# A change to a kernel

A Trainium2 kernel in raw Bass. Each change is traced through the code before it is run; then its result is given, and at the end why.

## The inputs

From the reference program:

~~~python
D_MODEL = 1024
BATCH = 1
SEQ = 512
DEPTH = 1
DEC_BATCH = 8
DEC_SEQ = 16
PAST_LEN = 512
CHUNK = 64
Q_BLOCK = 128
GDN_HEADS = 4
GDN_DK = 128
GDN_DV = 128
CONV_W = 4
DIFF_HEADS = 4
DIFF_DK = 64
DIFF_DV = 128
ROT_DIM = DIFF_DK // 4
ROPE_THETA = 500000.0
D_FF = 2816
EPS = 1e-6
GDN_QK = GDN_HEADS * GDN_DK
GDN_V = GDN_HEADS * GDN_DV
CONV_CH = 2 * GDN_QK + GDN_V
DIFF_QK = DIFF_HEADS * 2 * DIFF_DK
DIFF_V = DIFF_HEADS * DIFF_DV
MIX_WIDTH = GDN_V + DIFF_V
IN_SPLITS = [CONV_CH,
             CONV_CH + GDN_HEADS,
             CONV_CH + 2 * GDN_HEADS,
             CONV_CH + 2 * GDN_HEADS + GDN_V,
             CONV_CH + 2 * GDN_HEADS + GDN_V + DIFF_QK,
             CONV_CH + 2 * GDN_HEADS + GDN_V + 2 * DIFF_QK]
IN_COLS = IN_SPLITS[-1] + DIFF_V
kernel_name = 'hymba_gdn_diffattn_macaron_stream_step'
_drawn_inputs = setup_inputs
def setup_inputs(seed: int = 0) -> dict:
    key = jax.random.key(seed)
    ks = jax.random.split(key, 32)
    nrm = lambda i, shape, s: jax.random.normal(ks[i], shape, jnp.float32) * s
    dt = jnp.exp(jax.random.uniform(ks[9], (DEPTH, GDN_HEADS), jnp.float32, math.log(1e-3), math.log(1e-1)))
    return {
        'x_prompt': nrm(0, (BATCH, SEQ, D_MODEL), 1.0),
        'x_sample': nrm(1, (DEC_BATCH, DEC_SEQ, D_MODEL), 1.0),
        'cache_k': nrm(2, (DEPTH, DEC_BATCH, PAST_LEN, DIFF_HEADS, 2, DIFF_DK), 1.0),
        'cache_v': nrm(3, (DEPTH, DEC_BATCH, PAST_LEN, DIFF_HEADS, DIFF_DV), 1.0),
        'state_gdn': nrm(4, (DEPTH, DEC_BATCH, GDN_HEADS, GDN_DK, GDN_DV), 1.0),
        'state_conv': nrm(5, (DEPTH, DEC_BATCH, CONV_W - 1, CONV_CH), 1.0),
        'ffn1_norm': 1.0 + nrm(6, (DEPTH, D_MODEL), 0.02),
        'ffn1_w_gu': nrm(7, (DEPTH, D_MODEL, 2 * D_FF), D_MODEL ** -0.5),
        'ffn1_w_down': nrm(8, (DEPTH, D_FF, D_MODEL), D_FF ** -0.5),
        'mix_norm': 1.0 + nrm(10, (DEPTH, D_MODEL), 0.02),
        'w_in': nrm(11, (DEPTH, D_MODEL, IN_COLS), D_MODEL ** -0.5),
        'conv_w': nrm(12, (DEPTH, CONV_W, CONV_CH), CONV_W ** -0.5),
        'a_log': jnp.log(jax.random.uniform(ks[13], (DEPTH, GDN_HEADS), jnp.float32, 1.0, 16.0)),
        'dt_bias': dt + jnp.log(-jnp.expm1(-dt)),
        'gdn_out_norm': 1.0 + nrm(14, (DEPTH, GDN_DV), 0.02),
        'q_norm': 1.0 + nrm(15, (DEPTH, DIFF_DK), 0.02),
        'k_norm': 1.0 + nrm(16, (DEPTH, DIFF_DK), 0.02),
        'lambda_q': nrm(17, (DEPTH, 2, DIFF_DK), 0.1),
        'lambda_k': nrm(18, (DEPTH, 2, DIFF_DK), 0.1),
        'diff_out_norm': 1.0 + nrm(19, (DEPTH, DIFF_DV), 0.02),
        'w_out': nrm(20, (DEPTH, MIX_WIDTH, D_MODEL), MIX_WIDTH ** -0.5),
        'ffn2_norm': 1.0 + nrm(21, (DEPTH, D_MODEL), 0.02),
        'ffn2_w_gu': nrm(22, (DEPTH, D_MODEL, 2 * D_FF), D_MODEL ** -0.5),
        'ffn2_w_down': nrm(23, (DEPTH, D_FF, D_MODEL), D_FF ** -0.5),
    }
def setup_inputs(seed=0):
    import zlib
    import numpy as np
    out = dict(_drawn_inputs(seed))
    spreads = {}
    factors = {'ffn1_norm': 4.52,
     'gdn_out_norm': 8.0,
     'q_norm': 6.048,
     'lambda_q': 2.824,
     'lambda_k': 3.833,
     'diff_out_norm': 6.214,
     'ffn2_norm': 8.0}
    for name, (base, spread) in spreads.items():
        noise = np.random.default_rng([zlib.crc32(name.encode()), seed]).standard_normal(out[name].shape)
        drawn = base * np.exp(spread * noise) if base else spread * noise
        out[name] = __import__('jax').numpy.asarray(drawn.astype(out[name].dtype))
    for name, factor in factors.items():
        out[name] = (out[name] * factor).astype(out[name].dtype)
    return out
~~~

## The kernel

This version passes the check below. Parts that the changes do not touch are left out, as marked.

~~~python
import math
from contextlib import ExitStack
import numpy as np
import concourse.bass as bass
from concourse import mybir
F32 = mybir.dt.float32
F32R = mybir.dt.float32r
ALU = mybir.AluOpType
ACT = mybir.ActivationFunctionType
AX = mybir.AxisListType
P = 128
D = 1024
KT = D // P
PROMPT = 512
STREAMS, STEP = 8, 16
TOK = PROMPT + STREAMS * STEP
TT = TOK // P
FF = 2816
FT = FF // P
HALF = TOK // 2
EPS = 1e-6
BANK = 512
# ... lines 23 to 25 left out
HEADS = 4
DK = 64
MAPS = 2
CONV_T = 12
BA_COL, Z_COL = 1536, 1544
# ... lines 31 to 46 left out
    def put(name, a):
        at, w = CONST[name]
        c[:, at:at + w] = a
    i = np.arange(P)
    row, col = i[:, None], i[None, :]
# ... lines 52 to 73 left out
    def put(self, name, shape, dtype=F32):
        size = 4 * int(np.prod(shape[1:]))
        size = (size + 31) // 32 * 32
        assert self.at + size <= self.end, (name, self.at + size - self.end)
        t = self.nc.alloc_sbuf_tensor_at(name, shape, dtype, offset=self.at)
        self.at += size
        return t
def raw(t):
    return t.bitcast(F32)
def build(nc, io):
    ctx = ExitStack()
    sem = lambda name: ctx.enter_context(nc.semaphore(name))
    with ctx:
# ... lines 87 to 89 left out
        hT_hi = keep.put("hT_hi", [P, KT, TOK], F32R)
        hT_lo = keep.put("hT_lo", [P, KT, TOK], F32R)
# ... lines 92 to 102 left out
        ident = const("ident")
# ... lines 104 to 112 left out
        CH = [(0, 2), (2, 6), (6, 14), (14, 22)]
# ... lines 114 to 130 left out
        psum = [psum_all[:, i, :] for i in range(8)]
# ... lines 132 to 222 left out
        def norm_pe(pe, s, src=lambda t, c: x_norm[:, t % 2, c:c + P], ready=None):
# ... lines 224 to 239 left out
        def ffn_sync(sp, s, w_gu, w_down, before=None):
# ... lines 241 to 243 left out
            def load(j, slot):
                for which in range(2):
                    sp.dma_start(raw_gu[:, slot, which],
                                 gu[:, :, bass.ds(which * FF + j * P, P)]).then_inc(s.w[slot].sem, 16)
# ... lines 248 to 269 left out
            def split(j, slot):
                if slot == 0:
                    pass
                act.wait_ge(*s.w[slot](16 * (j - slot) + 32))
                for which in range(2):
                    nc.scalar.activation(gu_hi[:, slot, which], raw_gu[:, slot, which],
                                         ACT.Copy).then_inc(s.hi.sem, 1)
# ... lines 277 to 323 left out
            def split(j, slot):
                for which in range(2):
                    dve.wait_ge(*s.hi(2 * j + which + 1))
                    nc.vector.tensor_tensor(gu_lo[:, slot, which], raw_gu[:, slot, which],
                                            raw(gu_hi[:, slot, which]), ALU.subtract)\
                        .then_inc(s.lo.sem, 1)
# ... lines 330 to 372 left out
        def three(out, lhs_hi, lhs_lo, rhs_hi, rhs_lo, start, stop):
            nc.tensor.matmul(out, lhs_hi, rhs_hi, start=start, stop=False, skip_group_check=True)
            nc.tensor.matmul(out, lhs_hi, rhs_lo, start=False, stop=False, skip_group_check=True)
            return nc.tensor.matmul(out, lhs_lo, rhs_hi, start=False, stop=stop,
                                    skip_group_check=True)
        def ffn_pe(pe, s):
# ... lines 379 to 397 left out
            def down(half, j, slot, start, stop):
                pe.wait_ge(*s.dlo(2 * (half * FT + j) + 2))
                for t in range(TT):
                    if start and half == 1 and (TT + t) % 8 < TT:
                        pe.wait_ge(*s.res((TT + t) % 8 + 1))
                    tok = slice(t * P, (t + 1) * P)
# ... lines 404 to 421 left out
        sq_rows = [nc.alloc_sbuf_tensor_at(f"sq_rows{i}", [P, BANK], F32, offset=gain_at + 2048 * i)
# ... lines 423 to 427 left out
        qk_gain = small.put("qk_gain", [P, 2, DK])
        lam_in = small.put("lam_in", [P, 2, 2, DK])
        head_par = small.put("head_par", [P, 2, HEADS])
        gates = small.put("gates", [P, 20, TT, HEADS])
        ba = small.put("ba", [P, TT, 8])
        lam = small.put("lam", [P, 8])
        qk_ss = small.put("qk_ss", [P, 2, 3, TT * 8])
# ... lines 435 to 437 left out
        q_tok = mixm.put("q_tok", [P, TT, BANK])
        k_at = mixm.at
        k_tok = mixm.put("k_tok", [P, TT, BANK])
        v_at = mixm.at
        v_tok = mixm.put("v_tok", [P, TT, BANK])
        tok_at = mixm.at
        tok = mixm.put("tok", [P, TT, CONV_T, P])
        c_at = mixm.at
        cT = mixm.put("cT", [P, CONV_T, TOK])
# ... lines 447 to 452 left out
        hist = kb_mem.put("hist", [P, CONV_T, 28])
# ... lines 454 to 462 stand in the diff
        b_hi = dm.put("b_hi", [P, 2, BANK], F32R)
        b_lo = dm.put("b_lo", [P, 2, BANK], F32R)
        g1 = Region(nc, ARENA, h_at)
        H4 = [P, HEADS, P]
        qd, knT, kbT, qnT, kbg, kd, qdT, LT, QKT = (
            g1.put(n, H4) for n in "qd knT kbT qnT kbg kd qdT LT QKT".split())
        g2 = Region(nc, c_at, c_end)
        Rm, nwT, u_sb, S_p = (g2.put(n, H4) for n in "Rm nwT u_sb S_p".split())
# ... lines 471 to 485 left out
        q_bd = a1.put("q_bd", [P, STREAMS, HEADS, 32])
# ... lines 487 to 505 left out
        raw_o1 = wout2.put("raw_o1", [P, KT, BANK])
        mn, on = Norm(1), Norm(2)
# ... lines 508 to 514 stand in the diff
            scaled pooled tr_scaled act_T kbT_ready diff decay_exp decay kk masked ct r0 t0 t0c x_mm
            x_copied level_mm level_upd w_mm nw u_mm u_copied o_mm o_copied S_ready S_stored
# ... lines 517 to 523 left out
        s_gw = [sem(f"group_loaded{i}") for i in range(2)]
# ... lines 525 to 529 left out
        w_in = io["w_in"][0].rearrange("(k p) c -> p k c", p=P)
        w_out = io["w_out"][0].rearrange("(k p) c -> p k c", p=P)
        V = nc.vector
        def link(eng, s, n, ins):
            ins.then_inc(N[s], 1)
            eng.wait_ge(N[s], n)
        def bc(ap, n):
            return ap.unsqueeze(2).broadcast_to([ap.shape[0], ap.shape[1], n])
        def over(ap, n):
            return ap.unsqueeze(1).broadcast_to([ap.shape[0], n, ap.shape[1]])
        def conv_sync(sp):
            rows = conv_rows[:]
# ... lines 542 to 544 left out
            sp.dma_start(rows[24:28, :], io["conv_w"][0]).then_inc(N["conv_rows_loaded"], 16)
            def load(j, slot):
# ... lines 547 to 553 stand in the diff
                             (qk_gain[:, 0, :], io["q_norm"].to_broadcast([P, DK])),
                             (qk_gain[:, 1, :], io["k_norm"].to_broadcast([P, DK])),
                             (lam_in[:, 0], io["lambda_q"].to_broadcast([P, 2, DK])),
# ... lines 557 to 560 left out
                sp.dma_start(dst, src).then_inc(N["params_loaded"], 16)
            sp.dma_start(x_mid[0:PROMPT, :].rearrange("(t p) c -> p t c", p=P), x_tok[:, 0:4, :])\
                .then_inc(N["x_spilled"], 16)
            sp.dma_start(x_mid[PROMPT:TOK, :], x_tok[:, 4, :]).then_inc(N["x_spilled"], 16)
            with sp.Fori(1, CONV_T // 2) as pair:
                j = 2 * pair
# ... lines 567 to 582 stand in the diff
                nc.scalar.activation(cv_hi[:, slot], raw_cv[:, slot], ACT.Copy)\
                    .then_inc(N["conv_hi"], 1)
            def pad(j, slot):
                act.wait_ge(N["conv_product"], j + 1)
                a, b = psum[2 * slot], psum[2 * slot + 1]
                x = xp[:, slot, :]
                for dst, src in ((x[:, 3:3 + HALF], a[:, 0:HALF]),
# ... lines 590 to 592 left out
                    nc.scalar.activation(dst, src, ACT.Copy).then_inc(N["conv_padded"], 1)
# ... lines 594 to 600 left out
            with act.Fori(1, CONV_T // 2) as pair:
                j = 2 * pair
                act.wait_ge(N["conv_product"], j - 1)
# ... lines 604 to 607 left out
                act.wait_ge(N["conv_product"], j)
                split(j + 1, 1)
# ... lines 610 to 621 stand in the diff
            V.memset(xp[:, :, 0:3], 0.0).then_inc(N["pad_zero"], 1)
# ... lines 623 to 626 left out
            def split(j, slot):
                dve.wait_ge(N["conv_hi"], j + 1)
                V.tensor_tensor(cv_lo[:, slot], raw_cv[:, slot], raw(cv_hi[:, slot]), ALU.subtract)\
                    .then_inc(N["conv_lo"], 1)
            def conv(j, slot):
# ... lines 632 to 640 left out
                for i in range(4):
# ... lines 642 to 646 left out
                    else:
                        dve.wait_ge(s, n + 2 + 2 * i)
                        V.scalar_tensor_tensor(yp, x[:, i:i + PROMPT], w, yp, ALU.mult,
                                               ALU.add).then_inc(s, 1)
                        dve.wait_ge(s, n + 3 + 2 * i)
                        V.scalar_tensor_tensor(yq, streams(x)[:, :, i:i + 16], w, yq, ALU.mult,
                                               ALU.add).then_inc(s, 1)
# ... lines 654 to 656 left out
            with dve.Fori(1, CONV_T // 2) as pair:
# ... lines 658 to 660 left out
                conv(j - 1, 1)
# ... lines 662 to 671 stand in the diff
                    .then_inc(N["tail_rows"], 1)
        def conv_pe(pe):
# ... lines 674 to 678 left out
            def product(j, slot):
                for k in range(KT):
                    for part in range(2):
                        t = slice(part * HALF, (part + 1) * HALF)
                        last = three(psum[2 * slot + part][:, 0:HALF], cv_hi[:, slot, k, :],
                                     cv_lo[:, slot, k, :], hT_hi[:, k, t], hT_lo[:, k, t],
                                     k == 0, k == KT - 1)
                last.then_inc(N["conv_product"], 1)
            pe.wait_ge(*mn.lo(2 * TT))
            for slot in range(2):
                pe.wait_ge(N["conv_lo"], slot + 1)
                product(slot, slot)
            with pe.Fori(1, CONV_T // 2) as pair:
                for slot in range(2):
                    j = 2 * pair + slot
# ... lines 694 to 783 stand in the diff
            link(dve, "lam_chain", 4, V.tensor_scalar(lam[:, 5:6], lam[:, 4:5], LAM_INIT, None,
                                                      ALU.add))
# ... lines 786 to 804 stand in the diff
                       for i in range(4)]
# ... lines 806 to 865 stand in the diff
                c[0] += 1
                link(dve, "gate_chain", c[0], ins)
            beta_in, a_in = ba[:, :, 0:4], ba[:, :, 4:8]
            dt = over(head_par[:, 1, :], TT)
# ... lines 870 to 875 stand in the diff
            l(V.tensor_scalar(gt(G_A), gt(G_A), 0.0, None, ALU.max))
# ... lines 877 to 882 stand in the diff
            l(V.tensor_tensor(gt(G_E), gt(G_TOT), gt(G_CUM), ALU.subtract))
# ... lines 884 to 889 stand in the diff
            l(V.tensor_tensor(gt(G_KBG), gt(G_KB), gt(G_EC), ALU.mult))
# ... lines 891 to 896 stand in the diff
                .then_inc(N["gate_act"], 1)
            nc.scalar.activation(head_par[:, 0, :], head_par[:, 0, :], ACT.Exp)\
                .then_inc(N["gate_act"], 1)
# ... lines 900 to 912 stand in the diff
            nc.tensor.matmul(psum[6][:, 0:16], const("cum_p"), g[:, 0:4, :], start=True, stop=True)
            nc.tensor.matmul(psum[6][:, 16:20], const("cum_s"), g[:, 4, :], start=True, stop=True)
# ... lines 915 to 920 stand in the diff
# ... lines 921 to 923 left out
        def gdn_dve(dve, t):
# ... lines 925 to 968 left out
        def gdn_state_dve(dve, t):
# ... lines 970 to 1130 left out
            def load(h):
                if h >= 2:
                    pool.wait_ge(s_ss_out[h % 2], 16 * (h // 2))
                pool.dma_start(S_s[h % 2][:], st[:, h].rearrange("b k v -> k b v"))\
                    .then_inc(s_ss_in[h % 2], 16)
# ... lines 1136 to 1181 left out
        def streams_dve(dve):
# ... lines 1183 to 1199 left out
            for h in range(HEADS):
                S = S_s[h % 2]
# ... lines 1202 to 1213 left out
                for half in range(2):
                    part = S[:, 4 * half:4 * half + 4, :]
# ... lines 1216 to 1237 left out
        def gdn_out_act(act):
# ... lines 1239 to 1241 left out
            for t in range(TT):
                nc.scalar.activation(o_sq[:, t, :].rearrange("p (h d) -> p h d", d=P),
                                     tok[:, t, 0:4, :], ACT.Square).then_inc(N["og_act"], 1)
            act.wait_ge(N["og_chain"], 3)
            nc.scalar.activation(gt(G_D), gt(G_C), ACT.Sqrt).then_inc(N["og_act"], 1)
        def qkT_pe(pe):
            pe.wait_ge(N["group_evac"], 4 * TT)
            pe.wait_ge(N["qk_done"], 4)
            for n in range(2 * TT):
                w, t = n // TT, n % TT
                if n >= 4:
                    pe.wait_ge(N["qkT_copied"], QKC[n - 3])
                for h in range(HEADS):
# ... lines 1255 to 1261 stand in the diff
                w, t = n // TT, n % TT
                act.wait_ge(N["qkT_mm"], n + 1)
                if w == 0 and t == 4:
                    for m in range(MAPS):
                        rows = slice(DK * m, DK * m + DK)
                        nc.scalar.activation(
                            q_bd[rows, :, :, STEP * m:STEP * m + STEP].rearrange(
                                "p b h s -> p h b s"),
                            b4(n % 4)[rows].rearrange("p h (b s) -> p h b s", s=STEP), ACT.Copy)\
                            .then_inc(N["qkT_copied"], 1)
# ... lines 1272 to 1277 stand in the diff
                qt, h = UNITS[u]
# ... lines 1279 to 1281 left out
                for m in range(MAPS):
                    rows = slice(DK * m, DK * m + DK)
# ... lines 1284 to 1317 left out
        def att_dve(dve):
# ... lines 1319 to 1594 left out
        def wout_residual(dve, half, t):
            dve.wait_ge(N["wo_step"], (half + 1) * KT)
            cols = x_tok[:, t, half * BANK:(half + 1) * BANK]
            V.tensor_tensor(cols, psum[(half * TT + t) % 8], cols, ALU.add).then_inc(N["wo_res"], 1)
        def wout_pe(pe):
            pe.wait_ge(*on.lo(2 * TT))
            for n in range(2 * KT):
                half, k = n // KT, n % KT
                pe.wait_ge(N["wo_lo"], n + 1)
                for t in range(TT):
# ... lines 1605 to 1607 left out
                    last = three(psum[(half * TT + t) % 8], hT_hi[:, k, c], hT_lo[:, k, c],
                                 o_hi[:, n % 2], o_lo[:, n % 2], k == 0, k == KT - 1)
                last.then_inc(N["wo_step"], 1)
# ... lines 1611 to 1620 stand in the diff
                    yield from state(eng, t)
            yield from streams(eng)
        def by_turns(attention, delta):
            turn = 0
# ... lines 1625 to 1632 stand in the diff
        block = ctx.enter_context(nc.Block())
        @block.sync
        def _(sp):
# ... lines 1636 to 1639 left out
            sp.dma_start(consts[:], io["consts"]).then_inc(s_const, 16)
            sp.dma_start(gain[:], io["ffn1_norm"].to_broadcast([P, D])).then_inc(s_gain[0], 16)
# ... lines 1642 to 1656 left out
        def _(pool):
            pool.wait_ge(N["tail_rows"], 3)
# ... lines 1659 to 1676 stand in the diff
                if t == 3:
                    pool.wait_ge(N["S_ready"], 17)
# ... lines 1679 to 1685 left out
        def _(act):
            norm_act(act, f1.n, lambda e, t: e.wait_ge(s_x, 32) if t == 0 else None)
# ... lines 1688 to 1700 stand in the diff
            wout_act(act)
# ... lines 1702 to 1704 left out
        def _(dve):
# ... lines 1706 to 1708 left out
            dve.wait_ge(s_gain[1], 16)
# ... lines 1710 to 1727 stand in the diff
                split_dve(dve, on, t)
# ... lines 1729 to 1733 left out
        def _(pe):
            pe.wait_ge(s_const, 16)
            norm_pe(pe, f1.n)
# ... lines 1737 to 1748 stand in the diff
            norm_pe(pe, f2.n)
# ... lines 1750 to 1760 left out
def kernel(**inputs):
# ... lines 1762 to 1764 left out
    arrays, io = {}, {}
    consts, rotary = constants()
    for name, a in [(n, inputs[n]) for n in INPUTS] + [("consts", consts), ("rotary", rotary)]:
        a = np.ascontiguousarray(a)
        arrays[name] = a
        io[name] = nc.dram_tensor(name, a.shape, mybir.dt.from_np(a.dtype), kind="ExternalInput").ap()
    for name, shape in OUTPUTS.items():
        io[name] = nc.dram_tensor(name, shape, F32, kind="ExternalOutput").ap()
# ... lines 1773 to 1775 left out
~~~

## The check

Each version is built for the chip and then run in the instruction-level simulator with its race detector on. The run must end, and the outputs must be finite and agree with the reference within bounds. A version can fail by a data race, a semaphore race, a deadlock, NaN or inf, wrong values, a read of memory that it has not written, or a refusal by the build. The simulator fills memory that was never written with NaN and refuses most reads of bytes that still belong to an earlier tile.

## Change 1, to the kernel above

~~~diff
--- before.py
+++ after.py
@@ -454,9 +454,7 @@
         tail = kb_mem.put("tail", [P, CONV_T, 27])
         vb_mem = Region(nc, v_at, tok_at)
         conv_out = vb_mem.put("conv_out", [27, CONV_T * P])
-        raw_ba = vb_mem.put("raw_ba", [P, KT, 8])
-        ba_hi = vb_mem.put("ba_hi", [P, KT, 8], F32R)
-        ba_lo = vb_mem.put("ba_lo", [P, KT, 8], F32R)
+        baT = vb_mem.put("baT", [8, TOK])
         conv_rows = Region(nc, tok_at, c_at).put("conv_rows", [28, CONV_T * P])
         dm = Region(nc, d_at, d_end)
         raw_b = dm.put("raw_b", [P, 2, 4, BANK])
@@ -508,7 +506,7 @@
         N = {n: sem(n) for n in """
             x_spilled x_back params_loaded conv_rows_loaded hist_transposed hist_ready pad_zero
             conv_hi conv_lo conv_product conv_padded conv_sum conv_silu tail_transposed tail_rows
-            tail_stored ba_loaded ba_hi ba_lo ba_product ba_copied
+            tail_stored baT_copied ba_tr ba_copied
             group_hi group_lo group_step group_evac row_squares row_sums kv_stored
             lam_chain qk_chain act_qk qk_done lam_exp
             tok_tr tok_copied tok_sq tok_sums gate_chain gate_act g_product cs_ready rk_root
@@ -547,7 +545,6 @@
                 sp.dma_start(raw_cv[:, slot], w_in[:, :, bass.ds(j * P, P)]).then_inc(s_cvw[slot], 16)
             load(0, 0)
             load(1, 1)
-            sp.dma_start(raw_ba[:], w_in[:, :, BA_COL:BA_COL + 8]).then_inc(N["ba_loaded"], 16)
             sp.wait_ge(*mn.lo(2 * TT))
             for dst, src in ((gdn_gain[:], io["gdn_out_norm"].to_broadcast([P, P])),
                              (diff_gain[:], io["diff_out_norm"].to_broadcast([P, P])),
@@ -567,16 +564,26 @@
                 for slot in range(2):
                     sp.wait_ge(N["conv_lo"], j + slot - 1)
                     load(j + slot, slot)
+            sp.wait_ge(N["conv_lo"], CONV_T - 1)
+            load(CONV_T, 0)
             for hg in range(8):
-                g, kh = hg // 2, hg % 2
+                g, kh = GROUPS[hg // 2], hg % 2
                 if hg < 2:
-                    sp.wait_ge(N["conv_lo"], CONV_T)
-                    sp.wait_ge(N["conv_product"], CONV_T)
+                    sp.wait_ge(N["conv_lo"], CONV_T + 1)
+                    sp.wait_ge(N["conv_product"], CONV_T + 1)
                 else:
                     sp.wait_ge(N["group_lo"], 4 * (hg - 1))
                 sp.dma_start(raw_b[:, hg % 2],
                              w_in[:, 4 * kh:4 * kh + 4, Z_COL + BANK * g:Z_COL + BANK * (g + 1)])\
                     .then_inc(s_gw[hg % 2], 16)
+            sp.wait_ge(N["qk_done"], 4)
+            sp.wait_ge(N["group_evac"], 3 * TT)
+            for name, dims, src in (("k", "(h m d)", k_tok), ("v", "(h d)", v_tok)):
+                row = dims[1:-1]
+                sp.dma_start(io[f"{name}_prompt"][0, 0].rearrange(f"(t p) {row} -> p t {dims}", p=P),
+                             src[:, 0:4, :]).then_inc(N["kv_stored"], 16)
+                sp.dma_start(io[f"{name}_sample"][0].rearrange(f"b s {row} -> (b s) {dims}"),
+                             src[:, 4, :]).then_inc(N["kv_stored"], 16)
         def conv_act(act):
             def split(j, slot):
                 act.wait_ge(s_cvw[slot], 8 * (j - slot) + 16)
@@ -610,12 +617,16 @@
                 act.wait_ge(N["conv_sum"], 11 * j - 11)
                 pad(j, 0)
                 silu(j - 1)
+            act.wait_ge(N["conv_product"], CONV_T - 1)
+            split(CONV_T, 0)
             act.wait_ge(N["conv_sum"], 11 * (CONV_T - 2))
             pad(CONV_T - 1, 1)
             silu(CONV_T - 2)
             silu(CONV_T - 1)
-            act.wait_ge(N["ba_loaded"], 16)
-            nc.scalar.activation(ba_hi[:], raw_ba[:], ACT.Copy).then_inc(N["ba_hi"], 1)
+            act.wait_ge(N["conv_product"], CONV_T + 1)
+            for part in range(2):
+                nc.scalar.activation(baT[:, part * HALF:(part + 1) * HALF], psum[part][0:8, 0:HALF],
+                                     ACT.Copy).then_inc(N["baT_copied"], 1)
         def streams(x):
             return x[:, 515:667].rearrange("p (b s) -> p b s", s=19)
         def conv_dve(dve):
@@ -662,10 +673,9 @@
                 split(j + 1, 1)
                 dve.wait_ge(N["conv_sum"], 11 * j)
                 conv(j, 0)
+            split(CONV_T, 0)
             dve.wait_ge(N["conv_sum"], 11 * (CONV_T - 1))
             conv(CONV_T - 1, 1)
-            dve.wait_ge(N["ba_hi"], 1)
-            V.tensor_tensor(ba_lo[:], raw_ba[:], raw(ba_hi[:]), ALU.subtract).then_inc(N["ba_lo"], 1)
             for i in range(3):
                 dve.wait_ge(N["tail_transposed"], i + 1)
                 V.tensor_copy(conv_out[:, i * BANK:(i + 1) * BANK], psum[5 + i][0:27, :])\
@@ -694,90 +704,109 @@
                     pe.wait_ge(N["conv_lo"], j + 1)
                     pe.wait_ge(N["conv_padded"], 3 * j - 3)
                     product(j, slot)
-            pe.wait_ge(N["ba_lo"], 1)
-            pe.wait_ge(N["conv_padded"], 3 * CONV_T)
-            for t in range(TT):
-                for k in range(KT):
-                    c = slice(t * P, (t + 1) * P)
-                    last = three(psum[0][:, 8 * t:8 * t + 8], hT_hi[:, k, c], hT_lo[:, k, c],
-                                 ba_hi[:, k, :], ba_lo[:, k, :], k == 0, k == KT - 1)
-            last.then_inc(N["ba_product"], 1)
+            pe.wait_ge(N["conv_lo"], CONV_T + 1)
+            pe.wait_ge(N["conv_padded"], 3 * (CONV_T - 1))
+            product(CONV_T, 0)
             pe.wait_ge(N["conv_sum"], 11 * CONV_T)
             for i in range(3):
                 for c in range(4):
                     last = nc.tensor.transpose(psum[5 + i][0:27, c * P:(c + 1) * P],
                                                tail[:, 4 * i + c, :], ident)
                 last.then_inc(N["tail_transposed"], 1)
-        EVACS = [(0, 1), (2, 3, 4)] + [()] * (KT - 2)
+        GROUPS = (1, 2, 3, 0)
         def group_act(act):
-            for g in range(4):
-                for k in range(KT):
-                    n = g * KT + k
-                    act.wait_ge(s_gw[n // 4 % 2], 16 * (n // 8 + 1))
-                    if n == 0:
-                        act.wait_ge(N["conv_product"], CONV_T)
-                    elif n >= 2:
-                        act.wait_ge(N["group_step"], n - 1)
-                    nc.scalar.activation(b_hi[:, n % 2], raw_b[:, n // 4 % 2, n % 4], ACT.Copy)\
-                        .then_inc(N["group_hi"], 1)
-                    for t in EVACS[k] if g else ():
-                        evac(act, g - 1, t)
-            for t in range(TT):
-                evac(act, 3, t)
-        def evac(act, g, t):
-            act.wait_ge(N["group_step"], (g + 1) * KT)
-            if g == 2 and t == 0:
-                act.wait_ge(N["tail_transposed"], 3)
-            if g == 3 and t == 0:
-                act.wait_ge(N["tail_stored"], 32)
-            dst = (z, q_tok, k_tok, v_tok)[g][:, t, :]
-            nc.scalar.activation(dst, psum[t], ACT.Silu if g == 0 else ACT.Copy)\
-                .then_inc(N["group_evac"], 1)
-            if g in (1, 2):
-                m = (g - 1) * TT + t
-                act.wait_ge(N["group_evac"], g * TT + t + 1)
+            def split(n):
+                act.wait_ge(s_gw[n // 4 % 2], 16 * (n // 8 + 1))
+                if n >= 2:
+                    act.wait_ge(N["group_step"], n - 1)
+                nc.scalar.activation(b_hi[:, n % 2], raw_b[:, n // 4 % 2, n % 4], ACT.Copy)\
+                    .then_inc(N["group_hi"], 1)
+            def square(i, t):
+                m = i * TT + t
                 if m < 2:
                     act.wait_ge(N["conv_sum"], 11 * CONV_T)
                 else:
                     act.wait_ge(N["row_sums"], m - 1)
-                nc.scalar.activation(sq_rows[m % 2][:], dst, ACT.Square)\
+                act.wait_ge(N["group_evac"], m + 1)
+                nc.scalar.activation(sq_rows[m % 2][:], (q_tok, k_tok)[i][:, t, :], ACT.Square)\
                     .then_inc(N["row_squares"], 1)
+            rope = qk_act(act)
+            split(0)
+            for n in range(4 * KT):
+                i, k = n // KT, n % KT
+                if i and k == 0:
+                    for t in range(3):
+                        evac(act, i - 1, t)
+                if n + 1 < 4 * KT:
+                    split(n + 1)
+                yield
+                if i and k == 0:
+                    evac(act, i - 1, 3)
+                    evac(act, i - 1, 4)
+                if i in (1, 2) and 1 <= k <= TT:
+                    square(i - 1, k - 1)
+                if n >= ROPE_FROM:
+                    next(rope, None)
+                yield
+            for t in range(TT):
+                evac(act, 3, t)
+            yield
+        ROPE_FROM = KT + 6
+        def evac(act, i, t):
+            act.wait_ge(N["group_step"], (i + 1) * KT)
+            if i == 1 and t == 0:
+                act.wait_ge(N["tail_transposed"], 3)
+            if i == 2 and t == 0:
+                act.wait_ge(N["tail_stored"], 32)
+            dst = (q_tok, k_tok, v_tok, z)[i][:, t, :]
+            nc.scalar.activation(dst, psum[t], ACT.Silu if i == 3 else ACT.Copy)\
+                .then_inc(N["group_evac"], 1)
         def group_dve(dve):
-            def sums(g, t):
-                m = (g - 1) * TT + t
-                dve.wait_ge(N["row_squares"], m + 1)
-                V.tensor_reduce(qk_ss[:, g - 1, 0, 8 * t:8 * t + 8],
-                                sq_rows[m % 2][:].rearrange("p (c d) -> p c d", d=DK), AX.X,
-                                ALU.add).then_inc(N["row_sums"], 1)
-            for g in range(4):
-                for k in range(KT):
-                    n = g * KT + k
-                    dve.wait_ge(N["group_hi"], n + 1)
-                    V.tensor_tensor(b_lo[:, n % 2], raw_b[:, n // 4 % 2, n % 4],
-                                    raw(b_hi[:, n % 2]), ALU.subtract).then_inc(N["group_lo"], 1)
-                    for t in EVACS[k] if g in (2, 3) else ():
-                        sums(g - 1, t)
+            def split(n):
+                dve.wait_ge(N["group_hi"], n + 1)
+                V.tensor_tensor(b_lo[:, n % 2], raw_b[:, n // 4 % 2, n % 4],
+                                raw(b_hi[:, n % 2]), ALU.subtract).then_inc(N["group_lo"], 1)
+            rope = qk_dve(dve)
+            split(0)
+            for n in range(4 * KT):
+                i, k = n // KT, n % KT
+                if n + 1 < 4 * KT:
+                    split(n + 1)
+                yield
+                if i in (1, 2) and 1 <= k <= TT:
+                    m = (i - 1) * TT + k - 1
+                    dve.wait_ge(N["row_squares"], m + 1)
+                    V.tensor_reduce(qk_ss[:, i - 1, 0, 8 * (k - 1):8 * k],
+                                    sq_rows[m % 2][:].rearrange("p (c d) -> p c d", d=DK), AX.X,
+                                    ALU.add).then_inc(N["row_sums"], 1)
+                if n >= ROPE_FROM:
+                    next(rope, None)
+                yield
+            yield
         def group_pe(pe):
-            for g in range(4):
-                for k in range(KT):
-                    n = g * KT + k
-                    pe.wait_ge(N["group_lo"], n + 1)
-                    for t in range(TT):
-                        if k == 0:
-                            if g:
-                                pe.wait_ge(N["group_evac"], (g - 1) * TT + t + 1)
-                            elif t == 0:
-                                pe.wait_ge(N["conv_padded"], 3 * CONV_T)
-                                pe.wait_ge(N["ba_copied"], 1)
-                        c = slice(t * P, (t + 1) * P)
-                        last = three(psum[t], hT_hi[:, k, c], hT_lo[:, k, c], b_hi[:, n % 2],
-                                     b_lo[:, n % 2], k == 0, k == KT - 1)
-                    last.then_inc(N["group_step"], 1)
+            for n in range(4 * KT):
+                i, k = n // KT, n % KT
+                pe.wait_ge(N["group_lo"], n + 1)
+                for t in range(TT):
+                    if k == 0 and i:
+                        pe.wait_ge(N["group_evac"], (i - 1) * TT + t + 1)
+                    if n == 0 and t == 0:
+                        pe.wait_ge(N["conv_padded"], 3 * CONV_T)
+                        pe.wait_ge(N["baT_copied"], 2)
+                    if t == 3:
+                        yield
+                    c = slice(t * P, (t + 1) * P)
+                    last = three(psum[t], hT_hi[:, k, c], hT_lo[:, k, c], b_hi[:, n % 2],
+                                 b_lo[:, n % 2], k == 0, k == KT - 1)
+                last.then_inc(N["group_step"], 1)
+                yield
+            yield
         def qk_dve(dve):
             dve.wait_ge(N["params_loaded"], 16 * 9)
             prod = lam_in[:, 0]
             link(dve, "lam_chain", 1, V.tensor_tensor(prod, lam_in[:, 0], lam_in[:, 1], ALU.mult))
             V.tensor_reduce(lam[:, 0:2], prod, AX.X, ALU.add).then_inc(N["lam_chain"], 1)
+            yield
             dve.wait_ge(N["lam_exp"], 1)
             link(dve, "lam_chain", 3, V.tensor_tensor(lam[:, 4:5], lam[:, 2:3], lam[:, 3:4],
                                                       ALU.subtract))
@@ -786,19 +815,24 @@
             link(dve, "lam_chain", 5, V.scalar_tensor_tensor(
                 lam[:, 6:7], const("map1"), lam[:, 5:6], const("map0"), ALU.mult, ALU.add))
             link(dve, "lam_chain", 6, V.tensor_scalar(lam[:, 7:8], lam[:, 5:6], -1.0, None, ALU.mult))
-            n = 0
+            yield
             for w, x in enumerate((q_tok, k_tok)):
+                n = 10 * w
                 dve.wait_ge(N["row_sums"], TT * (w + 1))
-                dve.wait_ge(N["group_evac"], TT * (w + 2))
+                dve.wait_ge(N["group_evac"], TT * (w + 1))
                 link(dve, "qk_chain", n + 1, V.tensor_scalar(qk_ss[:, w, 1, :], qk_ss[:, w, 0, :],
                                                              1.0 / DK, EPS, ALU.mult, ALU.add))
                 V.reciprocal(qk_ss[:, w, 2, :], qk_ss[:, w, 1, :]).then_inc(N["qk_chain"], 1)
+                yield
                 dve.wait_ge(N["act_qk"], w + 1)
-                rows = x[:].rearrange("p t (c d) -> p (t c) d", d=DK)
-                link(dve, "qk_chain", n + 3, V.tensor_tensor(rows, rows, bc(qk_ss[:, w, 0, :], DK),
-                                                             ALU.mult))
-                link(dve, "qk_chain", n + 4, V.tensor_tensor(rows, rows,
-                                                             over(qk_gain[:, w, :], TT * 8), ALU.mult))
+                for p, (a, b) in enumerate(((0, 2), (2, TT))):
+                    rows = x[:, a:b, :].rearrange("p t (c d) -> p (t c) d", d=DK)
+                    link(dve, "qk_chain", n + 2 * p + 3, V.tensor_tensor(
+                        rows, rows, bc(qk_ss[:, w, 0, 8 * a:8 * b], DK), ALU.mult))
+                    yield
+                    link(dve, "qk_chain", n + 2 * p + 4, V.tensor_tensor(
+                        rows, rows, over(qk_gain[:, w, :], (b - a) * 8), ALU.mult))
+                    yield
                 v4 = x[:].rearrange("p t (c d) -> p t c d", d=DK)
                 x1, x2 = v4[:, :, :, 0:8], v4[:, :, :, 8:16]
                 tmp = [rope_tmp[:, i, :].rearrange("p (t c d) -> p t c d", c=8, d=8)
@@ -806,60 +840,77 @@
                 cos, sin = (rot[:, i].unsqueeze(2).broadcast_to([P, TT, 8, 8]) for i in range(2))
                 for i, (a, f) in enumerate(((x1, cos), (x2, sin), (x2, cos), (x1, sin))):
                     V.tensor_tensor(tmp[i], a, f, ALU.mult).then_inc(N["qk_chain"], 1)
-                dve.wait_ge(N["qk_chain"], n + 8)
+                yield
+                dve.wait_ge(N["qk_chain"], n + 10)
                 V.tensor_tensor(x1, tmp[0], tmp[1], ALU.subtract).then_inc(N["qk_done"], 1)
                 V.tensor_tensor(x2, tmp[2], tmp[3], ALU.add).then_inc(N["qk_done"], 1)
                 dve.wait_ge(N["qk_done"], 2 * w + 2)
-                n += 8
+                yield
         def qk_act(act):
             act.wait_ge(N["lam_chain"], 2)
             nc.scalar.activation(lam[:, 2:4], lam[:, 0:2], ACT.Exp).then_inc(N["lam_exp"], 1)
+            yield
+            yield
             for w in range(2):
-                act.wait_ge(N["qk_chain"], 8 * w + 2)
+                act.wait_ge(N["qk_chain"], 10 * w + 2)
                 nc.scalar.activation(qk_ss[:, w, 0, :], qk_ss[:, w, 2, :], ACT.Sqrt)\
                     .then_inc(N["act_qk"], 1)
+                for _ in range(7):
+                    yield
         (G_BETA, G_G, G_CUM, G_TOT, G_EC, G_ER, G_ET, G_RQ, G_RK, G_KB, G_KBG, G_KD, G_QD, G_A,
          G_B, G_C, G_D, G_SSQ, G_SSK, G_E) = range(20)
         gt = lambda i: gates[:, i]
         GB = [5, 6, 7]
         def tok_pe(pe):
+            pe.wait_ge(N["tail_rows"], 3)
+            for t in range(TT):
+                last = nc.tensor.transpose(psum[7][:, 8 * t:8 * t + 8], baT[:, t * P:(t + 1) * P],
+                                           ident[0:8, 0:8])
+            last.then_inc(N["ba_tr"], 1)
+            yield
             pe.wait_ge(N["conv_silu"], CONV_T)
-            pe.wait_ge(N["tail_rows"], 3)
-            for n in range(3 * TT):
-                t, w = n // 3, n % 3
-                if n >= 3:
-                    pe.wait_ge(N["tok_copied"], n - 2)
-                for h in range(HEADS):
-                    last = nc.tensor.transpose(psum[GB[w]][:, h * P:(h + 1) * P],
-                                               cT[:, 4 * w + h, t * P:(t + 1) * P], ident)
-                last.then_inc(N["tok_tr"], 1)
+            pe.wait_ge(N["ba_copied"], 1)
+            for t in range(TT):
+                for w in range(3):
+                    n = 3 * t + w
+                    if n >= 3:
+                        pe.wait_ge(N["tok_copied"], n - 2)
+                    for h in range(HEADS):
+                        last = nc.tensor.transpose(psum[GB[w]][:, h * P:(h + 1) * P],
+                                                   cT[:, 4 * w + h, t * P:(t + 1) * P], ident)
+                    last.then_inc(N["tok_tr"], 1)
+                yield
+                yield
         def tok_dve(dve):
-            for n in range(3 * TT):
-                t, w = n // 3, n % 3
-                dve.wait_ge(N["tok_tr"], n + 1)
-                V.tensor_copy(tok[:, t, 4 * w:4 * w + 4, :],
-                              psum[GB[w]].rearrange("p (h d) -> p h d", d=P))\
-                    .then_inc(N["tok_copied"], 1)
-                if n >= 3 and w < 2:
-                    tok_sum(dve, 2 * (t - 1) + w)
-            tok_sum(dve, 2 * TT - 2)
-            tok_sum(dve, 2 * TT - 1)
-        def tok_sum(dve, m):
-            t, w = m // 2, m % 2
-            dve.wait_ge(N["tok_sq"], m + 1)
-            V.tensor_reduce(gates[:, G_SSQ + w, t, :],
-                            sq_rows[w][:].rearrange("p (h d) -> p h d", d=P), AX.X, ALU.add)\
-                .then_inc(N["tok_sums"], 1)
+            dve.wait_ge(N["ba_tr"], 1)
+            V.tensor_copy(ba[:], psum[7][:, 0:40].rearrange("p (t c) -> p t c", c=8))\
+                .then_inc(N["ba_copied"], 1)
+            yield
+            for t in range(TT):
+                for w in range(3):
+                    dve.wait_ge(N["tok_tr"], 3 * t + w + 1)
+                    V.tensor_copy(tok[:, t, 4 * w:4 * w + 4, :],
+                                  psum[GB[w]].rearrange("p (h d) -> p h d", d=P))\
+                        .then_inc(N["tok_copied"], 1)
+                yield
+                for w in range(2):
+                    dve.wait_ge(N["tok_sq"], 2 * t + w + 1)
+                    V.tensor_reduce(gates[:, G_SSQ + w, t, :], (kbg, kd)[w][:], AX.X, ALU.add)\
+                        .then_inc(N["tok_sums"], 1)
+                yield
+            dve.wait_ge(N["tok_sums"], 2 * TT)
         def tok_act(act):
-            act.wait_ge(N["row_sums"], 2 * TT)
-            for m in range(2 * TT):
-                t, w = m // 2, m % 2
-                act.wait_ge(N["tok_copied"], 3 * t + w + 1)
-                if m >= 2:
-                    act.wait_ge(N["tok_sums"], m - 1)
-                nc.scalar.activation(sq_rows[w][:].rearrange("p (h d) -> p h d", d=P),
-                                     tok[:, t, 4 * w:4 * w + 4, :], ACT.Square)\
-                    .then_inc(N["tok_sq"], 1)
+            yield
+            act.wait_ge(N["x_spilled"], 32)
+            for t in range(TT):
+                yield
+                for w in range(2):
+                    act.wait_ge(N["tok_copied"], 3 * t + w + 1)
+                    if t:
+                        act.wait_ge(N["tok_sums"], 2 * t + w - 1)
+                    nc.scalar.activation((kbg, kd)[w][:], tok[:, t, 4 * w:4 * w + 4, :],
+                                         ACT.Square).then_inc(N["tok_sq"], 1)
+                yield
         def gate_dve(dve):
             c = [0]
             def l(ins):
@@ -870,6 +921,7 @@
             l(V.tensor_tensor(gt(G_A), a_in, dt, ALU.add))
             l(V.tensor_scalar(gt(G_B), gt(G_A), -1.0, None, ALU.mult))
             l(V.tensor_tensor(gt(G_B), gt(G_A), gt(G_B), ALU.min))
+            yield
             dve.wait_ge(N["gate_act"], 3)
             l(V.tensor_scalar(gt(G_C), gt(G_C), 1.0, None, ALU.add))
             l(V.reciprocal(gt(G_BETA), gt(G_C)))
@@ -877,6 +929,7 @@
             l(V.tensor_tensor(gt(G_A), gt(G_A), gt(G_D), ALU.add))
             l(V.scalar_tensor_tensor(gt(G_G), gt(G_A), -1.0, over(head_par[:, 0, :], TT), ALU.mult,
                                      ALU.mult))
+            yield
             dve.wait_ge(N["g_product"], 1)
             l(V.tensor_copy(gt(G_CUM), psum[6][:, 0:20].rearrange("p (t h) -> p t h", h=4)))
             l(V.tensor_copy(gt(G_TOT), psum[6][:, 32:52].rearrange("p (t h) -> p t h", h=4)))
@@ -884,6 +937,7 @@
             ss = gates[:, G_SSQ:G_SSQ + 2]
             l(V.tensor_scalar(gates[:, G_A:G_A + 2], ss, EPS, None, ALU.add))
             l(V.reciprocal(gates[:, G_C:G_C + 2], gates[:, G_A:G_A + 2]))
+            yield
             dve.wait_ge(N["gate_act"], 7)
             l(V.tensor_scalar(gt(G_RQ), gt(G_RQ), float(P) ** -0.5, None, ALU.mult))
             l(V.tensor_tensor(gt(G_KB), gt(G_RK), gt(G_BETA), ALU.mult))
@@ -891,6 +945,8 @@
             l(V.tensor_tensor(gt(G_KD), gt(G_RK), gt(G_ER), ALU.mult))
             V.tensor_tensor(gt(G_QD), gt(G_RQ), gt(G_EC), ALU.mult).then_inc(N["cs_ready"], 1)
             dve.wait_ge(N["cs_ready"], 1)
+            V.memset(S_p[:], 0.0).then_inc(N["S_ready"], 1)
+            yield
         def gate_act(act):
             act.wait_ge(N["gate_chain"], 3)
             nc.scalar.activation(gt(G_C), ba[:, :, 0:4], ACT.Exp, scale=-1.0)\
@@ -900,13 +956,18 @@
             nc.scalar.activation(gt(G_D), gt(G_B), ACT.Exp).then_inc(N["rk_root"], 1)
             act.wait_ge(N["rk_root"], 1)
             nc.scalar.activation(gt(G_D), gt(G_D), ACT.Ln, bias=1.0).then_inc(N["gate_act"], 1)
+            yield
+            yield
             act.wait_ge(N["gate_chain"], 11)
             for dst, src in ((G_EC, G_CUM), (G_ER, G_E), (G_ET, G_TOT)):
                 nc.scalar.activation(gt(dst), gt(src), ACT.Exp).then_inc(N["gate_act"], 1)
             act.wait_ge(N["gate_chain"], 13)
             nc.scalar.activation(gates[:, G_RQ:G_RQ + 2], gates[:, G_C:G_C + 2], ACT.Sqrt)\
                 .then_inc(N["gate_act"], 1)
+            yield
+            yield
         def gate_pe(pe):
+            yield
             pe.wait_ge(N["gate_chain"], 8)
             pe.wait_ge(N["tok_copied"], 3 * TT)
             g = gt(G_G)
@@ -915,6 +976,9 @@
             nc.tensor.matmul(psum[6][:, 32:48], const("ones"), g[:, 0:4, :], start=True, stop=True)
             nc.tensor.matmul(psum[6][:, 48:52], const("blk_s"), g[:, 4, :], start=True, stop=True)\
                 .then_inc(N["g_product"], 1)
+            yield
+            yield
+            yield
         LV = [7, 7, 7, 7, 4]
         CTB = [sum(LV[:t]) for t in range(TT + 1)]
         UPB = [sum(2 * (v - 1) - 1 for v in LV[:t]) for t in range(TT + 1)]
@@ -1255,7 +1319,14 @@
                     last = nc.tensor.transpose(psum[n % 4][:, hc(h)],
                                                (q_tok, k_tok)[w][:, t, hc(h)], ident)
                 last.then_inc(N["qkT_mm"], 1)
+                if n % 2:
+                    yield
         QKC = [0, 1, 2, 3, 4, 6, 7, 8, 9, 10, 11]
+        def qkT_dve(dve):
+            dve.wait_ge(N["group_step"], 4 * KT)
+            V.memset(q_bd[:], 0.0).then_inc(N["qbd_zero"], 1)
+            for _ in range(TT):
+                yield
         def qkT_act(act):
             act.wait_ge(N["qbd_zero"], 1)
             for n in range(2 * TT):
@@ -1272,6 +1343,8 @@
                 else:
                     dst = (qT, kTn)[w][:, :, t * P:(t + 1) * P]
                     nc.scalar.activation(dst, b4(n % 4), ACT.Copy).then_inc(N["qkT_copied"], 1)
+                if n % 2:
+                    yield
         UNITS = [(qt, h) for qt in range(4) for h in range(HEADS)]
         def att_pe(pe):
             def scores(u):
@@ -1611,10 +1684,14 @@
         s_wo = [sem(f"w_out_loaded{i}") for i in range(2)]
         psum_flat = psum_all[:].rearrange("p b c -> p (b c)")
         gls = small.put("stream_decay", [P, HEADS, STREAMS])
-        def attention_steps(eng, prompt, cache):
+        def attention_steps(eng, groups, heads, prompt, cache):
+            yield from groups(eng)
+            yield from heads(eng)
             yield from prompt(eng)
             yield from cache(eng)
-        def delta_steps(eng, tile, state, streams):
+        def delta_steps(eng, tokens, gates, tile, state, streams):
+            yield from tokens(eng)
+            yield from gates(eng)
             for t in range(TT):
                 yield from tile(eng, t)
                 if t < 4 and state is not None:
@@ -1625,8 +1702,7 @@
             attending = True
             while attending:
                 attending = next(attention, "end") is None
-                for _ in range(2 if turn % 4 == 3 else 1):
-                    next(delta, None)
+                next(delta, None)
                 turn += 1
             for _ in delta:
                 pass
@@ -1659,18 +1735,6 @@
             pool.dma_start(io["conv_prompt"][0, 0], conv_out[0:3, :]).then_inc(N["tail_stored"], 16)
             pool.dma_start(io["conv_sample"][0].rearrange("b w c -> (b w) c"), conv_out[3:27, :])\
                 .then_inc(N["tail_stored"], 16)
-            pool.wait_ge(N["group_step"], 4 * KT)
-            nc.gpsimd.memset(q_bd[:], 0.0).then_inc(N["qbd_zero"], 1)
-            pool.wait_ge(N["qk_done"], 4)
-            pool.wait_ge(N["group_evac"], 4 * TT)
-            for name, src in (("k", k_tok), ("v", v_tok)):
-                dims = "t h m d" if name == "k" else "t h d"
-                flat = "(t p) h m d -> p t (h m d)" if name == "k" else "(t p) h d -> p t (h d)"
-                pool.dma_start(io[f"{name}_prompt"][0, 0].rearrange(flat, p=P), src[:, 0:4, :])\
-                    .then_inc(N["kv_stored"], 16)
-                flat = "b s h m d -> (b s) (h m d)" if name == "k" else "b s h d -> (b s) (h d)"
-                pool.dma_start(io[f"{name}_sample"][0].rearrange(flat), src[:, 4, :])\
-                    .then_inc(N["kv_stored"], 16)
             pool.wait_ge(N["x_spilled"], 32)
             for t in range(TT):
                 gdn_pool(pool, t)
@@ -1688,13 +1752,8 @@
             ffn_act(act, f1)
             norm_act(act, mn, lambda e, t: e.wait_ge(*f1.res(6 + t)))
             conv_act(act)
-            group_act(act)
-            qk_act(act)
-            tok_act(act)
-            gate_act(act)
-            qkT_act(act)
-            by_turns(attention_steps(act, att_act, cache_act),
-                     delta_steps(act, gdn_act, None, streams_act))
+            by_turns(attention_steps(act, group_act, qkT_act, att_act, cache_act),
+                     delta_steps(act, tok_act, gate_act, gdn_act, None, streams_act))
             gdn_out_act(act)
             diff_out_act(act)
             split_act(act, on)
@@ -1710,18 +1769,8 @@
             norm_dve(dve, mn)
             dve.wait_ge(*mn.lo(2 * TT))
             conv_dve(dve)
-            dve.wait_ge(N["ba_product"], 1)
-            V.tensor_copy(ba[:], psum[0][:, 0:40].rearrange("p (t c) -> p t c", c=8))\
-                .then_inc(N["ba_copied"], 1)
-            group_dve(dve)
-            qk_dve(dve)
-            tok_dve(dve)
-            dve.wait_ge(N["tok_sums"], 2 * TT)
-            gate_dve(dve)
-            dve.wait_ge(N["x_spilled"], 32)
-            V.memset(S_p[:], 0.0).then_inc(N["S_ready"], 1)
-            by_turns(attention_steps(dve, att_dve, cache_dve),
-                     delta_steps(dve, gdn_dve, gdn_state_dve, streams_dve))
+            by_turns(attention_steps(dve, group_dve, qkT_dve, att_dve, cache_dve),
+                     delta_steps(dve, tok_dve, gate_dve, gdn_dve, gdn_state_dve, streams_dve))
             gdn_out_dve(dve)
             diff_out_dve(dve)
             for t in range(TT):
@@ -1737,12 +1786,8 @@
             ffn_pe(pe, f1)
             norm_pe(pe, mn)
             conv_pe(pe)
-            group_pe(pe)
-            tok_pe(pe)
-            gate_pe(pe)
-            qkT_pe(pe)
-            by_turns(attention_steps(pe, att_pe, cache_pe),
-                     delta_steps(pe, gdn_pe, gdn_state_pe, streams_pe))
+            by_turns(attention_steps(pe, group_pe, qkT_pe, att_pe, cache_pe),
+                     delta_steps(pe, tok_pe, gate_pe, gdn_pe, gdn_state_pe, streams_pe))
             norm_pe(pe, on, lambda t, c: (z if c < BANK else q_tok)[:, t, c % BANK:c % BANK + P],
                     lambda e, t, half: e.wait_ge(N["od_done" if half else "og_done"], t + 1))
             wout_pe(pe)
~~~

### Trace

**Step 1. Hunks in order.**
- Allocation: `raw_ba`, `ba_hi` and `ba_lo` go; `baT` [8, 640] enters `vb_mem`.
- Semaphores: `baT_copied` and `ba_tr` replace the four ba ones.
- `conv_sync`: a thirteenth load into slot 0, group order `GROUPS = (1, 2, 3, 0)`, and k/v stores moved from Pool to SP.
- `conv_act`, `conv_dve`, `conv_pe`: `split(12, 0)`, `product(12, 0)` and copies of banks 0 and 1 into `baT`.
- `group_*`: generators over banks 0 to 4, with `qk_*` run inside from n = 14.
- `qk_*`: yields, and `qk_chain` at 10 per tensor.
- `tok_*`: ba transposes into bank 7; squares go to `kbg`/`kd`.
- `gate_*`: yields, and the `S_p` memset moves in.
- `qkT_*`: yields, and the `q_bd` memset moves from Pool to DVE.
- `by_turns`: one delta step per attention step. The blocks start both streams straight after the conv.

**Step 2. Space.** `vb_mem` spans `v_tok`: 5·512·4 = 10240 bytes. `conv_out` takes 6144 and `baT` 2560, together 8704. It fits.

**Step 3. Thirteenth conv product.** `load(CONV_T, 0)` takes columns 1536 to 1663, so rows 0 to 7 of the product are the ba columns. Act waits for `s_cvw[0]` at 8·12+16 = 112; slot 0 is loaded for j = 0, 2, …, 12, seven loads, 112. The load waits for `conv_lo` 11, so `raw_cv` slot 0 is free. `split(12, 0)` on Act waits for `conv_product` 11, so product 10 has finished with `cv_hi`. The PE waits for `conv_padded` 33, which is `pad(10)` leaving banks 0 and 1. Closed.

**Step 4. baT lifetime.** Act writes it after `conv_product` 13. The PE waits `baT_copied` 2 at n = 0, before its transposes. `v_tok` overwrites it in `evac(2, t)` behind `group_step` 24. The transposes precede that step on the PE, where matmuls complete in program order. The output [128, 8] from [8, 128] with `ident[0:8, 0:8]` is consistent.

**Step 5. Group loops.** Turn 0: Act and DVE do splits 0 and 1, and the PE waits `group_lo` 1. For n = 1, Act's `split(2)` waits for `group_step` 1, given by the PE in turn 1. For n = 31, no split is left. `evac` sends q, k, v, z to the right tiles, matching columns 1, 2, 3, 0. The `tail_transposed` wait guards `k_tok` at i = 1 and `tail_stored` guards `v_tok` at i = 2, as their regions need.

**Step 6. Does the PE cross a turn at evacuation?** At n = 8, t = 3 the line `pe.wait_ge(N["group_evac"], (i - 1) * TT + t + 1)` stands before `if t == 3: yield`. So the PE needs `group_evac` 4 in turn 16, while Act calls `evac(act, i - 1, 3)` in turn 17, after its delta part of turn 16. Tokens take turns 0 to 10 and gates 11 to 14, so turn 16 is the second piece of `gdn_*`. If Act there waits, directly or through DVE, for the PE's same piece, the three engines lock. The bodies of `gdn_*` are left out, so this remains a possible deadlock at turns 16, 32 and 48, not a shown one.

**Step 7. Rope counts.** `qk_dve` starts at n = 14. Piece 2, at n = 16, waits for `row_sums` 5, whose sums end at n = 13. Act's `Sqrt` is its own piece 2 and waits for `qk_chain` 2. For w = 1 both are at piece 9, n = 23, with `row_sums` 10 met at n = 21. Per tensor the increments are 1, 2, 3 to 6, and 7 to 10, so `n + 10` holds. The last piece is at n = 29. Where `rope_tmp` lies is left out.

**Step 8. Token squares.** `kbg`/`kd` lie in the arena; Act waits for `x_spilled` 32 before its first write. For t = 4, w = 1 it waits `tok_sums` 8, the reduction of t = 3, w = 1. `S_p` overlies `cT`, whose transposes were all seen through `tok_tr` 15. These close. Generator lengths agree: tokens 11, gates 4, groups 65, heads 5 on each engine.

**Step 9. Who now orders the parameters before the gates?** The parameters are DMAs ending in `.then_inc(N["params_loaded"], 16)`. Nine are awaited by `dve.wait_ge(N["params_loaded"], 16 * 9)`, the first line of `qk_dve`. In the passing code `qk_dve(dve)` ran before `gate_dve(dve)`, so that wait also covered `head_par`.
Now `qk_dve` first advances at n = `ROPE_FROM` = 14, second half, which is turn 29. `gate_dve` first advances in turn 11. Its lines are `c = [0]`, the helper `l`, `dt = over(head_par[:, 1, :], TT)` and `l(V.tensor_tensor(gt(G_A), a_in, dt, ALU.add))`. None waits for `params_loaded`.

**Step 10. Could another edge cover head_par?** `x_spilled`, `s_cvw` and `s_gw` belong to other DMAs. SP issues the parameter loads before the later conv loads and the group loads, but the Trainium skill's DMA page says that completion is not FIFO per issuing engine, and that only the full count means that a DMA's data has landed. `tok_dve` waits on `ba_tr`, `tok_tr`, `tok_sq` and `tok_sums`, none descending from the parameter semaphore. Act's in-place `Exp` of `head_par[:, 0, :]` waits only `gate_chain` 3, and its own rope piece comes at turn 29 too. A few conv lines are left out, but no printed conv work needs these parameters. The DMA write of `head_par` and the DVE read are therefore unordered, on every schedule. In simulated time the small load has very likely landed, so values would be right; the ordering is still missing.

**Step 11. Remaining places.** The SP k/v stores wait for `qk_done` 4 and `group_evac` 15, which cover k and v. The `q_bd` memset waits for `group_step` 32. `tok_pe` waits for `tail_rows` 3 before bank 7 and for `ba_copied` before reusing it.

**Step 12. Weighing.** The unordered pair on `head_par` occurs in turn 11 and does not depend on timing. The possible lock of step 6 begins no earlier than turn 16 and rests on lines left out. The forecast is that the race detector reports the DVE read of `head_par` against its load; deadlock is the second candidate.

Verdict before the run: it fails with a data race (chance of passing: 8 in 100).

### Result

The version deadlocked.

~~~text
DeadlockException: Deadlock detected!
simulate(): machine quiescent with 25 timeline(s) still parked — deadlock:
  core 0 I-1099: parked on SemWait { wait: SyncWait { sync_type: semaphore, id: 175, ant_name: Some("tr_scaled"), wait_mode: sem_ge_imm, wait_value: Some(4), wait_reg: None }, receive_overhead_ns: 8 }
  core 0 I-271: parked on SemWait { wait: SyncWait { sync_type: semaphore, id: 153, ant_name: Some("group_lo"), wait_mode: sem_ge_imm, wait_value: Some(12), wait_reg: None }, receive_overhead_ns: 0 }
  core 0 I-3094: parked on SemWait { wait: SyncWait { sync_type: semaphore, id: 175, ant_name: Some("tr_scaled"), wait_mode: sem_ge_imm, wait_value: Some(5), wait_reg: None }, receive_overhead_ns: 7 }
  core 0 I-404: parked on SemWait { wait: SyncWait { sync_type: semaphore, id: 182, ant_name: Some("masked"), wait_mode: sem_ge_imm, wait_value: Some(1), wait_reg: None }, receive_overhead_ns: 35 }
[cut]
~~~

## Trying a fix

Step 6: in the cut message `group_lo` 12 fits SP's load hg = 4 and `tr_scaled` 4 and 5 likely turn-16 waits, while the PE sits at `group_evac` 4. Yielding before that wait cures turns 16, 32 and 48. Step 9's missing `params_loaded` wait goes into `gate_dve`.

~~~diff
--- before.py
+++ after.py
@@ -789,4 +789,6 @@
                 pe.wait_ge(N["group_lo"], n + 1)
                 for t in range(TT):
+                    if t == 3:
+                        yield
                     if k == 0 and i:
                         pe.wait_ge(N["group_evac"], (i - 1) * TT + t + 1)
@@ -794,6 +796,4 @@
                         pe.wait_ge(N["conv_padded"], 3 * CONV_T)
                         pe.wait_ge(N["baT_copied"], 2)
-                    if t == 3:
-                        yield
                     c = slice(t * P, (t + 1) * P)
                     last = three(psum[t], hT_hi[:, k, c], hT_lo[:, k, c], b_hi[:, n % 2],
@@ -917,4 +917,5 @@
                 c[0] += 1
                 link(dve, "gate_chain", c[0], ins)
+            dve.wait_ge(N["params_loaded"], 16 * 9)
             beta_in, a_in = ba[:, :, 0:4], ba[:, :, 4:8]
             dt = over(head_par[:, 1, :], TT)
~~~

In turn 16 the PE now needs only `group_evac` 3, which Act gives before its delta piece; counts 4 and 5 are needed in turn 17, where Act evacuates tiles 3 and 4 first. Bank 3 is still written only after its evacuation. The parameter wait adds no cycle and orders Act's `Exp` through `gate_chain` 3. The remaining risk is memory reuse in left-out lines, such as `rope_tmp`, now reached before the groups end. A pass is somewhat likelier than not. Chance of passing: 66 in 100.

The patched version passed the check.

The run confirms that the two edits together pass; the patched version was not run on a chip. Moving the `yield` cures the deadlock and keeps the interleaving. The added `params_loaded` wait could not free a parked engine, so the moved `yield` is what did. That the `tr_scaled` waits belong to turn 16 was a guess at left-out `gdn_*` lines. That the PE sat at `group_evac` 4 was inferred too: the printed part of the message does not show that wait. SP's wait for `group_lo` 12 fits turn 16, where DVE has given only 10, and rules out turns 32 and 48. The `params_loaded` wait was not tested alone, so its need is not proven. It holds the gates, and what stands behind them on DVE, until all nine parameter loads land. The check reported no other fault.

## Why change 1 failed

The rule comes from the code: `by_turns` runs one attention piece, then one delta piece, in order on each engine. A wait in an attention piece must not need something another engine does in a later turn, where a delta piece that comes first on that engine needs the waiting one. Before the change each engine finished its group program before its first `gdn_*` piece, so no such piece could stand between the wait and its evacuation. A chip would hang too (not run): its engines also wait on semaphores in program order, and the Trainium skill's page on hangs names unsatisfiable waits.

The trace in hindsight. Step 6 found the mechanism and the turn, then left it as "a possible deadlock". Step 12 ranked it below the race. The printed order decides most of it: the PE wait stands before the `yield`, Act's matching `evac` after one, and a delta piece shared by the engines lies between.

Step 9 reads the printed lines rightly, but step 10 claimed from them an unordered pair on `head_par` "on every schedule". Turn 11 precedes turn 16, yet the run ended in a deadlock and not in a reported race. The claim assumed that no order stands in the left-out lines and that the checker gives none to loads issued from one engine; neither was checked. The patched version adds the wait, so its pass does not show whether the pair was unordered. The Trainium skill's DMA page says that completion is not FIFO per issuing engine, but also that a semaphore increment lands after every earlier write from its own DMA engine. Later SP loads spread over all 16 engines might therefore cover the parameters, an order that step 10 did not weigh. Waiting for the parameters' own full count does not depend on how later loads are spread.

The counts in steps 3, 7 and 8 hold on recount.

To carry over. When straight engine programs become generators run by turns, write down for each cross-engine wait the turn of the wait and the turn of its increment. A wait placed just before a `yield` whose increment stands after the partner's `yield` makes each engine's other stream part of the dependency.
